# A change to a kernel

A Trainium2 kernel in Tile. Each change is traced through the code before it is run; then its result is given, and at the end why.

## The inputs

From the reference program:

~~~python
D_MODEL = 1024
BATCH = 1
SEQ = 1024
DEPTH = 1
GRID_W = 64
CTX_LEN = 256
RET_HEADS = 4
RET_DK = 128
RET_DV = 128
RET_CHUNK = 128
GLA_HEADS = 4
GLA_DK = 64
GLA_DV = 128
GLA_RANK = 16
GLA_TAU = 16.0
GLA_CHUNK = 64
RET_WIDTH = RET_HEADS * RET_DV
GLA_WIDTH = GLA_HEADS * GLA_DV
D_MIX = RET_WIDTH + GLA_WIDTH
D_FF = 2816
N_MOD = 9
ROPE_BASE = 10000.0
EPS = 1e-6
IN_WIDTHS = (RET_HEADS * RET_DK, RET_HEADS * RET_DK, RET_WIDTH, RET_WIDTH,
             GLA_HEADS * GLA_DK, GLA_HEADS * GLA_DK, GLA_WIDTH, GLA_WIDTH, GLA_RANK, GLA_RANK)
IN_COLS = sum(IN_WIDTHS)
IN_SPLITS = tuple(int(v) for v in np.cumsum(IN_WIDTHS)[:-1])
kernel_name = "hybrid_retention_gla_macaron_dit"
~~~

The reference program's inputs, by name, type and shape:

~~~text
x: float32 [1, 1024, 1024]
c: float32 [1, 1024]
ctx: float32 [1, 256, 1024]
c_ctx: float32 [1024]
ada_w: float32 [1, 1024, 9216]
ada_b: float32 [1, 9216]
norm1_w: float32 [1, 1024]
ffn1_w1: float32 [1, 1024, 2816]
ffn1_w3: float32 [1, 1024, 2816]
ffn1_w2: float32 [1, 2816, 1024]
norm2_w: float32 [1, 1024]
w_in: float32 [1, 1024, 3616]
ret_decay_f: float32 [1, 4]
ret_decay_b: float32 [1, 4]
ret_norm_w: float32 [1, 512]
gla_gate_w_f: float32 [1, 16, 256]
gla_gate_b_f: float32 [1, 256]
gla_gate_w_b: float32 [1, 16, 256]
gla_gate_b_b: float32 [1, 256]
gla_norm_w: float32 [1, 512]
w_out: float32 [1, 1024, 1024]
norm3_w: float32 [1, 1024]
ffn2_w1: float32 [1, 1024, 2816]
ffn2_w3: float32 [1, 1024, 2816]
ffn2_w2: float32 [1, 2816, 1024]
final_norm_w: float32 [1024]
~~~

## The kernel

This version passes the check below. Parts that the changes do not touch are left out, as marked.

~~~python
from contextlib import ExitStack
import numpy as np
import concourse.bass as bass
import concourse.tile as tile
from concourse import mybir
from concourse._compat import with_exitstack
F32 = mybir.dt.float32
F32R = mybir.dt.float32r
AF = mybir.ActivationFunctionType
ALU = mybir.AluOpType
PSUM = bass.MemoryType.PSUM
P = 128
D = 1024
KD = D // P
DFF = 2816
NF = DFF // P
LAT = 1024
CTX = 256
EPS = 1e-6
TGS = ((0, 512), (512, 512), (1024, 256))
ALLTG = (0, 1, 2)
LATTG = (0, 1)
class Trunk:
    def __init__(self, ctx, tc, I, out):
        self.tc, self.nc, self.I, self.out = tc, tc.nc, I, out
        self.ctx = ctx
        self.uid = 0
        self.cp = ctx.enter_context(tc.tile_pool(name="cp", bufs=1))
        self.hp = ctx.enter_context(tc.tile_pool(name="hp", bufs=1))
        self.mixd = self.nc.dram_tensor("mixd", (D, LAT), F32, kind="Internal").ap()
        self.xd = self.nc.dram_tensor("xd", (D, LAT), F32, kind="Internal").ap()
        for n, s in (("cgk", (256, CTX)), ("crk", (512, CTX)), ("cgv", (CTX, 512)), ("crv", (CTX, 512)), ("s0g", (4, P, P)),
                     ("s0r", (4, P, 2, P))):
            setattr(self, n, self.nc.dram_tensor(n, s, F32, kind="Internal").ap())
    def n(self, base):
        self.uid += 1
        return f"{base}_{self.uid}"
    def tile(self, pool, shape, dtype, tag, bufs=1):
        return pool.tile(shape, dtype, tag=tag, name=self.n(tag), bufs=bufs)
    def split(self, src, hi, lo, eng=None):
        nc = self.nc
        nc.scalar.activation(hi, src, AF.Copy)
        (eng or nc.vector).tensor_tensor(out=lo, in0=src, in1=hi.bitcast(F32), op=ALU.subtract)
    def load_w(self, src, pool=None, eng=None):
        nc = self.nc
        wc, nraw, nw = self.ring
        n = src.shape[1]
        raw = self.tile(self.wp, [P, wc], F32, "raw", nraw)[:, :n]
        hi = self.tile(pool or self.wp, [P, wc], F32R, "whi", 1 if pool else nw)[:, :n]
        lo = self.tile(pool or self.wp, [P, wc], F32R, "wlo", 1 if pool else nw)[:, :n]
        with self.tc.high_priority(offset=0 if eng else WPRI):
            nc.sync.dma_start(raw, src)
            self.split(raw, hi, lo, eng)
        return hi, lo
    def mm3(self, ps, wa, xa, start, stop):
        nc = self.nc
        nc.tensor.matmul(ps, wa[0], xa[0], start=start, stop=False)
        nc.tensor.matmul(ps, wa[0], xa[1], start=False, stop=False)
        nc.tensor.matmul(ps, wa[1], xa[0], start=False, stop=stop)
    def consts(self):
        nc, I, cp = self.nc, self.I, self.cp
        self.ones = self.tile(cp, [P, P], F32, "ones")
        nc.vector.memset(self.ones, 1.0)
        self.mhalf = self.tile(cp, [P, 8], F32, "mhalf")
        nc.vector.memset(self.mhalf, -0.5)
        self.ident = self.tile(cp, [P, P], F32, "ident")
        nc.sync.dma_start(self.ident, I["ident"])
        self.cols = self.tile(cp, [P, I["cols"].shape[1]], F32, "cols")
        nc.sync.dma_start(self.cols, I["cols"])
    def cond(self):
        self.mod = [self.tile(self.cp, [P, 72], F32, "modl"), self.tile(self.cp, [P, 40], F32, "modc")]
        self.cs = [self.cond_row("c"), self.cond_row("c_ctx")]
    def cond_row(self, name):
        nc = self.nc
        t = self.tile(self.dp, [P, D], F32, "cond" + name)
        nc.sync.dma_start(t[0:1], self.I[name])
        for o in (0, 512):
            ps = self.psB()
            nc.tensor.matmul(ps, self.ones[0:1, :], t[0:1, o:o + 512], start=True, stop=True)
            nc.scalar.activation(t[:, o:o + 512], ps, AF.Silu)
        return t
    def mod_col(self, j, ctxs, pool=None):
        nc = self.nc
        hs = []
        for o in (0, 512):
            t = self.tile(self.dp, [P, 512], F32, "ada", 3) if pool is None else self.tile(pool, [P, 512], F32, "ada", 5)
            nc.sync.dma_start(t, self.I["adaT"][j, :, o:o + 512])
            hs.append(t)
        w = {1: "norm1_w", 4: "norm2_w", 7: "norm3_w"}.get(j // 8)
        for s in ctxs:
            m = self.mod[s][:, j:j + 1]
            for i, t in enumerate(hs):
                junk = self.tile(self.dp, [P, 512], mybir.dt.bfloat16, "junk", 1)
                nc.vector.tensor_tensor_reduce(out=junk, in0=t, in1=self.cs[s][:, 512 * i:512 * i + 512], scale=1.0,
                                               scalar=m if i else self.col("ada_b")[:, j:j + 1],
                                               op0=ALU.mult, op1=ALU.add, accum_out=m)
            if w:
                nc.vector.tensor_scalar(out=m, in0=m, scalar1=1.0, scalar2=self.col(w)[:, j % 8:j % 8 + 1],
                                        op0=ALU.add, op1=ALU.mult)
            elif j // 8 in (2, 8):
                nc.vector.tensor_scalar(out=m, in0=m, scalar1=0.5, scalar2=None, op0=ALU.mult)
    def mcol(self, m, s=0):
        return self.mod[s][:, 8 * m:8 * m + 8]
    def col(self, name):
        o, n = COLS[name]
        return self.cols[:, o:o + n]
    def scr(self, pool, tag, bufs=2):
        if self.small:
            return self.tile(pool, [P, CTX], F32, {"nacc": "ghi2", "nrb": "ghi2"}.get(tag, "glo2"), 2)
        return self.tile(pool, [P, 512], F32, tag, bufs)
    def rstd(self, xk, n, pool):
        nc = self.nc
        nb = n // P
        acc = self.scr(pool, "nacc", 1)
        for k in range(KD):
            if k == 0:
                nc.scalar.activation(acc[:, :n], xk[k], AF.Square)
            else:
                sq = self.scr(pool, "nsq")
                nc.scalar.activation(sq[:, :n], xk[k], AF.Square)
                nc.vector.tensor_tensor(out=acc[:, :n], in0=acc[:, :n], in1=sq[:, :n], op=ALU.add)
        ps = self.psN()
        for b in range(nb):
            nc.tensor.matmul(ps[:, b:b + 1], acc[:, b * P:(b + 1) * P], self.ones[:, 0:1], start=True, stop=True)
        r = self.tile(pool, [P, 8], F32, "nr", 2)
        nc.vector.tensor_scalar(out=r[:, :nb], in0=ps[:, :nb], scalar1=1.0 / D, scalar2=EPS, op0=ALU.mult, op1=ALU.add)
        nc.gpsimd.tensor_tensor(out=r[:, :nb], in0=r[:, :nb], in1=self.mhalf[:, :nb], op=ALU.pow)
        pr = self.psN()
        for b in range(nb):
            dg = self.tile(pool, [P, P], F32, "ndiag", 1 if self.small else 2)
            nc.vector.tensor_scalar(out=dg, in0=self.ident, scalar1=r[:, b:b + 1], scalar2=None, op0=ALU.mult)
            nc.tensor.matmul(pr[:, b * P:(b + 1) * P], self.ones, dg, start=True, stop=True)
        rb = self.scr(pool, "nrb")
        nc.scalar.copy(rb[:, :n], pr[:, :n])
        return rb[:, :n]
    def norm_k(self, tg, k, a, b, rb, pool):
        nc = self.nc
        n = TGS[tg][1]
        t = self.scr(pool, "nt")[:, :n]
        hi, lo = self.h[tg][k]
        nc.vector.scalar_tensor_tensor(out=t, in0=self.x[tg][k], scalar=a[:, k:k + 1], in1=rb, op0=ALU.mult, op1=ALU.mult)
        nc.scalar.activation(hi, t, AF.Identity, bias=b[:, k:k + 1])
        nc.vector.scalar_tensor_tensor(out=lo, in0=t, scalar=b[:, k:k + 1], in1=hi.bitcast(F32), op0=ALU.add,
                                       op1=ALU.subtract)
    def norm_mod(self, tg, a, b, pool):
        rb = self.rstd(self.x[tg], TGS[tg][1], pool)
        for k in range(KD):
            self.norm_k(tg, k, a, b, rb, pool)
    def alloc_h(self, tgs, pool):
        for tg in tgs:
            n = TGS[tg][1]
            self.h[tg] = [(self.tile(pool, [P, n], F32R, f"hh{tg}{k}"), self.tile(pool, [P, n], F32R, f"hl{tg}{k}"))
                          for k in range(KD)]
    def ffn(self, w1, w3, w2, gates, tgs, last, pool, ws, first, between=None, done=None, after=None):
        nc, I = self.nc, self.I
        g = {}
        def s1(ps, tg):
            n = TGS[tg][1]
            s = self.tile(pool, [P, 512], F32, "silu", 3)
            nc.scalar.activation(s[:, :n], ps[:, :n], AF.Silu)
            return s
        def s3(ps, s, f, tg):
            n = TGS[tg][1]
            nc.vector.tensor_tensor(out=s[:, :n], in0=s[:, :n], in1=ps[:, :n], op=ALU.mult)
            hi = self.tile(pool, [P, n], F32R, f"ghi{tg}", 2)
            lo = self.tile(pool, [P, n], F32R, f"glo{tg}", 2)
            self.split(s[:, :n], hi, lo)
            g[f, tg] = (hi, lo)
        def Y(fs, order, after=None):
            w = [self.load_w(I[w2][f]) for f in fs]
            for tg, o, n in order:
                for m in range(KD):
                    ps = self.psB()
                    for i, f in enumerate(fs):
                        self.mm3(ps[:, :n], [t[:, m * P:(m + 1) * P] for t in w[i]], [t[:, o:o + n] for t in g[f, tg]],
                                 i == 0, i == len(fs) - 1)
                    x = self.x[tg][m][:, o:o + n]
                    nc.vector.scalar_tensor_tensor(out=x, in0=ps[:, :n], scalar=gates[int(tg == 2)][:, m:m + 1],
                                                   in1=x, op0=ALU.mult, op1=ALU.add)
                if after:
                    after(tg, o, n)
        def H(w, tg):
            ps = self.psB() if tg == 2 else self.psA()
            self.proj(w, tg, ps)
            return ps
        def pair(f, tgs):
            w = self.load_w(I[w1][f])
            ss = {tg: s1(H(w, tg), tg) for tg in tgs}
            w = self.load_w(I[w3][f])
            for tg in tgs:
                s3(H(w, tg), ss[tg], f, tg)
        rng = lambda tgs: [(tg, 0, TGS[tg][1]) for tg in tgs]
        for tg in first:
            n = TGS[tg][1]
            pss = [self.psA() for _ in range(4)]
            for k in range(KD):
                for i in range(4):
                    self.mm3(pss[i][:, :n], self.wslice(ws[i], k), self.h[tg][k], k == 0, k == KD - 1)
            for f in range(2):
                s3(pss[2 * f + 1], s1(pss[2 * f], tg), f, tg)
        prev, cur = (0, 1), first
        for f in range(2, NF, 2):
            w = self.load_w(I[w1][f])
            ss = {tg: s1(H(w, tg), tg) for tg in cur}
            if f > 2 and prev:
                Y(prev, rng(cur))
            w = self.load_w(I[w3][f])
            for tg in cur:
                s3(H(w, tg), ss[tg], f, tg)
            if between:
                between(f)
            if f == 2:
                Y(prev, rng(cur))
            pair(f + 1, cur)
            prev = (f, f + 1)
            if f == 2 and cur != tgs:
                rest = [tg for tg in tgs if tg not in cur]
                Y(prev, rng(cur))
                for q in ((0, 1), (2, 3)):
                    for e in q:
                        pair(e, rest)
                    Y(q, rng(rest))
                prev, cur = None, tgs
        if done:
            done()
        Y(prev, last, after)
    def first_w(self, w1, w3, pool, eng=None):
        I = self.I
        return [self.load_w(I[n][f], pool if (n, f) == (w3, 1) else None, eng) for f in range(2) for n in (w1, w3)]
    def load_x(self, pools, tgs):
        nc, I = self.nc, self.I
        for tg in tgs:
            o, n = TGS[tg]
            self.x[tg] = []
            for k in range(KD):
                t = self.tile(pools[tg], [P, n], F32, f"x{tg}{k}")
                src = I["xT"][k * P:(k + 1) * P, o:o + n] if tg < 2 else I["ctxT"][k * P:(k + 1) * P, :]
                nc.sync.dma_start(t, src)
                self.x[tg].append(t)
    def pe_order(self):
        return self.tc.manual_schedule(engines={mybir.EngineType.PE})
    def lg_setup(self):
        nc, I, cp = self.nc, self.I, self.cp2
        x = self.tile(cp, [P, 8], F32, "lgx")
        nc.sync.dma_start(x, I["decay"].broadcast_to([P, 8]))
        e = self.tile(cp, [P, 8], F32, "lge")
        nc.vector.memset(e, float(np.e))
        u = self.tile(cp, [P, 8], F32, "lgu")
        nc.vector.tensor_scalar(out=u, in0=x, scalar1=-1.0, scalar2=None, op0=ALU.mult)
        nc.vector.tensor_tensor(out=u, in0=u, in1=x, op=ALU.min)
        nc.gpsimd.tensor_tensor(out=u, in0=e, in1=u, op=ALU.pow)
        t = self.tile(cp, [P, 8], F32, "lgt")
        nc.vector.tensor_scalar(out=t, in0=u, scalar1=2.0, scalar2=None, op0=ALU.add)
        nc.vector.reciprocal(t, t)
        nc.vector.tensor_tensor(out=u, in0=u, in1=t, op=ALU.mult)
        nc.vector.tensor_tensor(out=t, in0=u, in1=u, op=ALU.mult)
        nc.vector.tensor_scalar(out=e, in0=t, scalar1=1.0 / 19, scalar2=1.0 / 17, op0=ALU.mult, op1=ALU.add)
        for m in (15, 13, 11, 9, 7, 5, 3, 1):
            nc.vector.tensor_tensor(out=e, in0=e, in1=t, op=ALU.mult)
            nc.vector.tensor_scalar(out=e, in0=e, scalar1=1.0 / m, scalar2=None, op0=ALU.add)
        nc.vector.tensor_tensor(out=e, in0=e, in1=u, op=ALU.mult)
        nc.vector.tensor_scalar(out=x, in0=x, scalar1=0.0, scalar2=None, op0=ALU.min)
        nc.vector.scalar_tensor_tensor(out=x, in0=e, scalar=-2.0, in1=x, op0=ALU.mult, op1=ALU.add)
        self.lg = x
        self.kd = {}
        for i, (nm, s, pos) in enumerate((("f", 0, 2), ("f0", 0, 3), ("b", 4, 0), ("b1", 4, 1))):
            t = self.tile(cp, [P, 4], F32, "kd" + nm)
# ... lines 268 to 271 left out
        self.cdec = self.tile(cp, [P, 8], F32, "cdec")
        nc.scalar.activation(self.cdec, x, AF.Exp, scale=float(P))
    def mix_setup(self):
        nc, I, cp = self.nc, self.I, self.cp2
        self.tab = self.tile(cp, [P, POSC + 4], F32, "tab")
        nc.sync.dma_start(self.tab, I["tab"])
        self.lg_setup()
        self.wg = self.tile(cp, [64, 4 * P], F32, "wg")
        nc.vector.memset(self.wg, 0.0)
        wv = self.wg.rearrange("r (h d) -> r h d", h=4)
        for o in (0, 32):
            nc.sync.dma_start(wv[o:o + 16, :, 0:64], I["wgf"].rearrange("r (h d) -> r h d", h=4))
            nc.sync.dma_start(wv[o + 16:o + 32, :, 64:128], I["wgb"].rearrange("r (h d) -> r h d", h=4))
        self.p89Tc = self.tile(cp, [32, CTX], F32, "p89Tc")
        self.p89T = {}
    def masks(self, pool):
        nc = self.nc
        self.msk = {}
        for i, h in enumerate((2, 4, 8, 16)):
            t = self.tile(pool, [P, P], F32, "mskf", 1)
            nc.sync.dma_start(t, self.I["lvlmask"][i])
            m = self.tile(pool, [P, P], mybir.dt.uint8, f"msk{h}")
# ... lines 294 to 296 left out
        for h in (1, 2, 4, 8, 16):
            self.zq[h] = [self.tile(pool, [P, 512], F32, f"z{n}{h}") for n in "qk"]
            for t in self.zq[h]:
                nc.gpsimd.memset(t, 0.0)
    def wslice(self, w, k):
        return [t[:, k * P:(k + 1) * P] for t in w]
    def proj(self, w, tg, ps, ks=tuple(range(KD))):
        n = TGS[tg][1]
        for k in ks:
            self.mm3(ps[:, :n], self.wslice(w, k), self.h[tg][k], k == ks[0], k == ks[-1])
    def load_v(self, pr, gla):
        if gla and pr == 0:
            src, per, width = self.I["wgv0"], 4, 288
        else:
            src, per, width = (self.I["wgv1"] if gla else self.I["wrv"][pr]), 4, 256
        ws = [self.load_w(src[i]) for i in range(src.shape[0])]
        return lambda k: [t[:, (k % per) * width:(k % per + 1) * width] for t in ws[k // per]], width
    def proj_v(self, pr, gla, tgs, vt, pool, dst=None):
        nc = self.nc
        wk, width = self.load_v(pr, gla)
        for tg in tgs:
            n = TGS[tg][1]
            if width > 256:
                pT = self.psB()
            for c in range(n // P):
                ps = self.psA()
                for k in range(KD):
                    hh = [t[:, c * P:(c + 1) * P] for t in self.h[tg][k]]
                    self.mm3(ps[:, :width], hh, wk(k), k == 0, k == KD - 1)
                if dst is None:
                    nc.scalar.copy(vt[:, 4 * tg + c, :], ps[:, :256])
                else:
                    t = self.tile(pool, [P, 256], F32, "ce", 4)
                    nc.scalar.copy(t, ps[:, :256])
                    nc.sync.dma_start(dst[c * P:(c + 1) * P, pr * 256:(pr + 1) * 256], t)
                if width > 256:
                    r = self.tile(pool, [P, 32], F32, "p89", 2)
                    nc.scalar.copy(r, ps[:, 256:288])
                    nc.tensor.transpose(pT[:32, c * P:(c + 1) * P], r, self.ident)
            if width > 256:
                if tg == 2:
                    nc.scalar.copy(self.p89Tc, pT[:32, :n])
                else:
                    if tg == 0:
                        t = self.tile(pool, [64, n], F32, "p89T", 1)
                    self.p89T[tg] = t[32 * tg:32 * tg + 32]
                    nc.scalar.copy(self.p89T[tg], pT[:32, :n])
    def psA(self):
        return self.tile(self.pp, [P, 512], F32, "psa", 4)
    def psB(self):
        return self.tile(self.pp, [P, 512], F32, "psb", 4)
    def dup(self, dst, src, u, n):
        nc = self.nc
        s = src[64 * u:64 * u + 64, :n]
        nc.sync.dma_start(dst[0:64, :n], s)
        nc.sync.dma_start(dst[64:128, :n], s)
    def gates(self, h, p89T, n, pool, step, X, wo=0):
        nc = self.nc
        zp = self.psB()
        nc.tensor.matmul(zp[:, :n], self.wg[wo:wo + 32, h * P:(h + 1) * P], p89T, start=True, stop=True)
        bias = self.col("gla_b")[:, h:h + 1]
        a, gm = self.t2(pool), self.t2(pool)
        nc.scalar.activation(a[:, :n], zp[:, :n], AF.Abs, bias=bias)
        nc.vector.tensor_scalar(out=gm[:, :n], in0=zp[:, :n], scalar1=bias, scalar2=0.0, op0=ALU.add, op1=ALU.min)
        nc.scalar.activation(a[:, :n], a[:, :n], AF.Exp, scale=-1.0)
        nc.scalar.activation(a[:, :n], a[:, :n], AF.Ln, bias=1.0)
        nc.vector.tensor_tensor(out=gm[:, :n], in0=gm[:, :n], in1=a[:, :n], op=ALU.subtract)
        for o in range(0, n, P):
            nc.vector.tensor_tensor_scan(X[:, o:o + P], self.ones, gm[:, o:o + P], X[:, o - 1:o] if o % step else 0.0,
                                         ALU.mult, ALU.add)
        return gm
    def ctx_gla(self, h, pool):
# ... lines 369 to 375 left out
        X, E = self.t2(pool)[:, :n], self.t2(pool)[:, :n]
        gm = self.gates(h, self.p89Tc, n, pool, CTX, X)
        T = self.tile(pool, [P, 1], F32, "cT", 2)
# ... lines 379 to 388 left out
        ps = self.psB()
# ... lines 390 to 409 left out
        ps = self.psB()
# ... lines 411 to 415 left out
    def ctx_k(self, pool):
        nc, I = self.nc, self.I
        def feat(src, dst):
            w = self.load_w(src)
            ps = self.psB()
            self.proj(w, 2, ps)
            t = self.tile(pool, [P, 512], F32, "silu", 3)
            nc.scalar.copy(t[:, :CTX], ps[:, :CTX])
            nc.sync.dma_start(dst, t[:, :CTX])
        for pr in range(2):
            feat(I["wgk"][pr], self.cgk[pr * P:(pr + 1) * P])
        for h in range(4):
            feat(I["wrk"][h], self.crk[h * P:(h + 1) * P])
    def ctx_v(self, pool):
        for pr in range(2):
            self.proj_v(pr, True, (2,), None, pool, self.cgv)
        for pr in range(2):
            self.proj_v(pr, False, (2,), None, pool, self.crv)
    def t2(self, pool):
        return self.tile(pool, [P, 512], F32, "t2", NT2)
    def gate_proj(self, wsrc, pool):
        nc = self.nc
        w = self.load_w(wsrc)
        out = []
        for tg in LATTG:
            ps = self.psA()
            self.proj(w, tg, ps)
            t = self.tile(pool, [P, 512], F32, "sg", 4)
            nc.scalar.activation(t, ps, AF.Silu)
            out.append(t)
        return out
    def finish(self, on, tg, wcol, sg, hb, pool):
# ... lines 448 to 451 left out
        if sg is None:
            t = self.tile(pool, [P, 512], F32, "qk", 8)
# ... lines 454 to 459 left out
    def pow_half(self, r, ss, scale):
        nc = self.nc
        n = r.shape[1]
        nc.vector.tensor_scalar(out=r, in0=ss, scalar1=scale, scalar2=EPS, op0=ALU.mult, op1=ALU.add)
        nc.gpsimd.tensor_tensor(out=r, in0=r, in1=self.mhalf[:, :n], op=ALU.pow)
    def gla_proj_pair(self, pr, pool):
        nc, I = self.nc, self.I
        vt = self.tile(pool, [P, 8, 256], F32, "vt", 2)
        self.proj_v(pr, True, LATTG, vt, pool)
        qk = []
        for nm in ("wgq", "wgk"):
            w = self.load_w(I[nm][pr])
            for tg in LATTG:
                ps = self.psA()
                self.proj(w, tg, ps)
                t = self.tile(pool, [P, 512], F32, "qk", 8)
# ... lines 476 to 478 left out
    def ret_proj(self, h, pool):
        nc, I = self.nc, self.I
        out = {}
        ws = [self.load_w(I[nm][h]) for nm in ("wrq", "wrk")]
        for tg in LATTG:
            rope = self.tile(pool, [P, 2, 512], F32, "rope", 1)
            nc.sync.dma_start(rope, I["rope"][:, :, tg * 512:(tg + 1) * 512])
            for i in range(2):
                ps = self.psA()
                self.proj(ws[i], tg, ps)
                raw = self.tile(pool, [P, 512], F32, "rq", 1)
                nc.scalar.activation(raw, ps, AF.Copy, scale=1.0 if i else float(P) ** -0.5)
                sw = self.tile(pool, [P, 512], F32, "rs", 1)
                for a in range(4):
                    nc.sync.dma_start(sw[32 * a:32 * a + 32], raw[32 * (a ^ 1):32 * (a ^ 1) + 32])
                t = self.tile(pool, [P, 512], F32, "qk", 8)
# ... lines 495 to 499 left out
    def gla_gates(self, h, tg, pool):
        nc = self.nc
        L = self.tile(pool, [P, 512], F32, "L", 2)
# ... lines 503 to 512 left out
        src, o, n = g, 0, 256
# ... lines 514 to 520 left out
    def gla_mix(self, h, vt, qp, kp, sg, pool):
# ... lines 522 to 525 left out
        A, B, g, L, sc, big = {}, {}, {}, {}, {}, {}
        us = slice(64 * u, 64 * u + 64)
        for tg in LATTG:
            A[tg], B[tg] = self.tile(pool, [P, 512], F32, f"A{tg}"), self.tile(pool, [P, 512], F32, f"B{tg}")
# ... lines 530 to 532 left out
        for hs in (1, 2, 4, 8, 16, 32, 64):
            blk = lambda t: t.rearrange("p (n t) -> p n t", t=2 * hs)
            lo, hi = slice(0, hs), slice(hs, 2 * hs)
            for tg in LATTG:
                a, bb = A[tg], B[tg]
                if hs <= 16:
# ... lines 539 to 554 left out
                    elif hs == 1:
                        sc[tg] = self.tile(pool, [P, 512], F32, "sc", 2)
# ... lines 557 to 574 left out
        S = self.tile(pool, [P, 16, P], F32, "S", 1)
# ... lines 576 to 578 left out
        for tg in LATTG:
# ... lines 580 to 594 left out
        U = lambda sl, c: psU[c // 4][sl, (c % 4) * P:(c % 4 + 1) * P]
# ... lines 596 to 600 left out
        for tg in LATTG:
# ... lines 602 to 609 left out
            ss = self.tile(pool, [P, 4], F32, "ss", 2)
            nc.vector.tensor_reduce(out=ss, in_=c3(sq), axis=mybir.AxisListType.X, op=ALU.add)
            r = self.tile(pool, [P, 4], F32, "rr", 2)
# ... lines 613 to 618 left out
    def ret_mix(self, h, vt, q, k, sg, pool):
# ... lines 620 to 622 left out
        dec = self.tile(pool, [P, 4, P], F32, "dec", 1)
# ... lines 624 to 629 left out
        S = self.tile(pool, [P, 16, P], F32, "S", 1).rearrange("p (d c) e -> p d c e", d=2)
# ... lines 631 to 633 left out
        for tg in LATTG:
# ... lines 635 to 640 left out
        for d, tg in ((0, 0), (1, 1), (0, 1), (1, 0)):
# ... lines 642 to 656 left out
        for tg in LATTG:
# ... lines 658 to 677 left out
            st = self.tile(pool, [P, 4, 6], F32, "bst", 2)
            mv = self.tile(pool, [P, 4, 2], F32, "bmv", 2)
# ... lines 680 to 683 left out
            r = self.tile(pool, [P, 4], F32, "rr", 2)
# ... lines 685 to 691 left out
    def lat_phase(self, pool):
        nc, I = self.nc, self.I
        self.masks(pool)
        self.late = {}
        gp, rv = {}, {}
        def gla_in(pr):
            gp[pr] = self.gla_proj_pair(pr, pool)
        def gla(h):
            sg = self.gate_proj(I["wgg"][h], pool)
            self.gla_mix(h, *gp[h // 2], sg, pool)
        def ret_in(pr):
            rv[pr] = self.tile(pool, [P, 8, 256], F32, "vt", 2)
            self.proj_v(pr, False, LATTG, rv[pr], pool)
        def ret(h, gate=True):
            q, k = self.ret_proj(h, pool)
            sg = self.gate_proj(I["wrg"][h], pool) if gate else None
            self.ret_mix(h, rv[h // 2], q, k, sg, pool)
        gla_in(0)
        for h in range(4):
            self.ctx_gla(h, pool)
        for h in range(4):
            self.ctx_ret(h, pool)
        gla(0)
        ret_in(0)
        ret(0)
        gla(1)
        ret(1)
        gla_in(1)
        gla(2)
        gla(3)
        ret_in(1)
        ret(2, False)
        ret(3, False)
        self.late_sg = {h: self.gate_proj(I["wrg"][h], pool) for h in (2, 3)}
    def dump(self, tiles):
        for tg in LATTG:
            o, n = TGS[tg]
            for k in range(KD):
                self.nc.sync.dma_start(self.out[k * P:(k + 1) * P, o:o + n], tiles[tg][k])
    def mixed_in(self, pool):
        nc = self.nc
        for tg in LATTG:
            for k in KORD:
                if (k, tg) in self.late:
                    raw = self.late[k, tg]
                    nc.vector.tensor_tensor(out=raw, in0=raw, in1=self.late_sg[k][tg], op=ALU.mult)
                else:
                    raw = self.tile(self.wp, [P, self.ring[0]], F32, "raw", self.ring[1])[:, :512]
                    nc.sync.dma_start(raw, self.mixd[k * P:(k + 1) * P, tg * 512:(tg + 1) * 512])
                self.split(raw, *self.h[tg][k])
    def mixed_out(self, gcol, after):
        nc, I = self.nc, self.I
        for tg in LATTG:
            for m in range(KD):
                w = self.load_w(I["wo"][m])
                ps = self.psA()
                self.proj(w, tg, ps, KORD)
                x = self.x[tg][m]
                nc.vector.scalar_tensor_tensor(out=x, in0=ps, scalar=gcol[:, m:m + 1], in1=x, op0=ALU.mult, op1=ALU.add)
            after(tg)
    def final(self, tg, o, n, pool):
        nc = self.nc
        xs = [t[:, o:o + n] for t in self.x[tg]]
        rb = self.rstd(xs, n, pool)
        c = tg * 512 + o
        for k in range(KD):
            t = self.tile(pool, [P, 512], F32, "no", 8)
            nc.vector.scalar_tensor_tensor(out=t[:, :n], in0=xs[k], scalar=self.col("final_norm_w")[:, k:k + 1],
                                           in1=rb, op0=ALU.mult, op1=ALU.mult)
            nc.sync.dma_start(self.out[k * P:(k + 1) * P, c:c + n], t[:, :n])
    def run(self, stop=None):
        nc, tc = self.nc, self.tc
        S = {}
        def opn(name, side="left"):
            S[name] = tc.tile_pool(name=name, bufs=1, reuse_waits="tile", side=side)
            return S[name].__enter__()
        def cls(name):
            S[name].__exit__(None, None, None)
        self.small = False
        self.pp = self.ctx.enter_context(self.tc.tile_pool(name="pp", bufs=1, space=PSUM, reuse_waits="tile"))
        self.wp, self.ring = opn("wp"), (D, 3, 3)
        self.consts()
        self.x, self.h = {}, {}
        hc, xc, xp = opn("hc", "right"), opn("xc", "right"), opn("xp", "right")
        self.dp = opn("dp", "right")
        f1 = opn("f1w")
        n1 = opn("n1")
        self.psN = self.psB
        self.load_x((xp, xp, xc), (0,))
        self.cond()
        self.alloc_h((0, 1), self.hp)
        self.alloc_h((2,), hc)
        rb = self.rstd(self.x[0], 512, n1)
        for k in range(KD):
            self.mod_col(8 + k, (0,), n1)
            self.mod_col(k, (0,), n1)
            self.norm_k(0, k, self.mcol(1), self.mcol(0), rb, n1)
            if k == 0:
                ws = self.first_w("w11", "w13", f1, nc.gpsimd)
        self.load_x((xp, xp, xc), (1, 2))
        self.norm_mod(1, self.mcol(1), self.mcol(0), n1)
        cls("n1")
        f1 = opn("f1")
        todo = [(8 * m + k, (0,)) for m in (2,) for k in range(KD)]
        todo += [(8 * m + k, (1,)) for k in range(KD) for m in (1, 0)]
        todo += [(16 + k, (1,)) for k in range(KD)]
        todo += [(8 * m + k, (0, 1) if m < 5 else (0,)) for m in (4, 3, 5, 7, 6, 8) for k in range(KD)]
        todo.reverse()
        def between(f):
            for _ in range(32 if f == 2 else 6):
                if todo:
                    with tc.high_priority(offset=-LOWPRI):
                        self.mod_col(*todo.pop())
            if f == 2:
                self.small = True
                self.psN = self.psB
                self.norm_mod(2, self.mcol(1, 1), self.mcol(0, 1), f1)
                self.psN = self.psA
                self.small = False
        def done():
            cls("dp")
            self.n2 = opn("n2")
        def after(tg, o, n):
            s = int(tg == 2)
            self.alloc_h((tg,), hc if s else self.hp)
            if tg == 1:
                self.ctx_k(f1)
            self.norm_mod(tg, self.mcol(4, s), self.mcol(3, s), self.n2)
            for k in range(KD if not s else 0):
                c = TGS[tg][0]
                nc.sync.dma_start(self.xd[k * P:(k + 1) * P, c:c + n], self.x[tg][k])
        self.psN = self.psA
        last = [(2, 0, 256), (0, 0, 512), (1, 0, 512)]
        self.ffn("w11", "w13", "w12", [self.mcol(2, 0), self.mcol(2, 1)], ALLTG, last, f1, ws, LATTG, between, done,
                 after)
        cls("n2"), cls("f1"), cls("f1w"), cls("wp"), cls("xp"), cls("xc")
        self.wp, self.ring = opn("wp"), (1152, 2, 2)
        self.cp2 = opn("cp2")
        self.mix_setup()
        mc = opn("mc")
        self.ctx_v(mc)
        cls("mc"), cls("hc")
        mx = opn("mx")
        self.lat_phase(mx)
        self.alloc_h((0, 1), self.hp)
        self.mixed_in(mx)
        cls("mx"), cls("cp2"), cls("wp")
        self.wp, self.ring = opn("wp"), (D, 3, 3)
        xp = opn("xp")
        self.x = {}
        for tg in LATTG:
            o, n = TGS[tg]
            self.x[tg] = [self.tile(xp, [P, n], F32, f"x{tg}{k}") for k in range(KD)]
            for k in range(KD):
                nc.sync.dma_start(self.x[tg][k], self.xd[k * P:(k + 1) * P, o:o + n])
        n3 = opn("n3")
        self.psN = self.psB
        self.mixed_out(self.mcol(5), lambda tg: (self.alloc_h((tg,), self.hp),
                                                 self.norm_mod(tg, self.mcol(7), self.mcol(6), n3)))
        f2w = opn("f2w")
        ws = self.first_w("w21", "w23", f2w)
        f2 = opn("f2")
        self.psN = self.psA
        last = [(0, 0, 512), (1, 0, 256), (1, 256, 256)]
        self.ffn("w21", "w23", "w22", [self.mcol(8)], LATTG, last, f2, ws, LATTG,
                 after=lambda tg, o, n: self.final(tg, o, n, n3))
        cls("f2"), cls("f2w"), cls("n3"), cls("xp"), cls("wp")
NT2 = 5
POSC = 6 * P
WPRI = 200
LOWPRI = 600
KORD = (0, 4, 1, 5, 6, 7, 2, 3)
COLS = {}
_o = 0
for _n, _w in (("ada_b", 72), ("norm1_w", 8), ("norm2_w", 8), ("norm3_w", 8), ("final_norm_w", 8),
               ("ret_norm_w", 4), ("gla_norm_w", 4), ("gla_b", 4)):
    COLS[_n] = (_o, _w)
    _o += _w
@with_exitstack
def trunk(ctx, tc, I, out, stop=None):
    Trunk(ctx, tc, I, out).run(stop)
def layout(inputs):
    g = {k: np.ascontiguousarray(v) for k, v in inputs.items()}
    c = np.ascontiguousarray
    A = {}
    A["xT"] = c(g["x"][0].T)
    A["ctxT"] = c(g["ctx"][0].T)
    A["c"] = c(g["c"].reshape(1, D))
    A["c_ctx"] = c(g["c_ctx"].reshape(1, D))
    A["adaT"] = c(g["ada_w"][0].T).reshape(72, P, D)
    def cols(v):
        return v.reshape(-1, P).T
    bf, bb = (g[f"gla_gate_b_{d}"][0].reshape(4, 64) for d in "fb")
    g["gla_b"] = np.concatenate([bf, bb], axis=1)
    A["cols"] = c(np.concatenate([cols(g[n].reshape(-1)) for n in COLS], axis=1))
    for i in (1, 2):
        for j in (1, 3):
            w = g[f"ffn{i}_w{j}"][0].reshape(KD, P, NF, P).transpose(2, 1, 0, 3)
            A[f"w{i}{j}"] = c(w).reshape(NF, P, D)
        A[f"w{i}2"] = g[f"ffn{i}_w2"][0].reshape(NF, P, D)
    w = g["w_in"][0]
    parts = np.split(w, np.cumsum([512] * 4 + [256] * 2 + [512] * 2), axis=1)
    def chunks(m):
        return c(m.reshape(KD, P, -1, P).transpose(2, 1, 0, 3)).reshape(-1, P, D)
    for nm, i in (("wrq", 0), ("wrk", 1), ("wrg", 3), ("wgq", 4), ("wgk", 5), ("wgg", 7)):
        A[nm] = chunks(parts[i])
    def vpack(m, per):
        kk = -(-KD // per)
        m = m.reshape(KD, P, m.shape[1])
        m = np.concatenate([m, np.zeros((kk * per - KD,) + m.shape[1:], m.dtype)], axis=0)
        m = m.reshape(kk, per, P, -1).transpose(0, 2, 1, 3).reshape(kk, P, -1)
        return c(m)
    A["wrv"] = np.stack([vpack(parts[2][:, i * 256:(i + 1) * 256], 4) for i in range(2)])
    A["wgv0"] = vpack(np.concatenate([parts[6][:, :256], parts[8]], axis=1), 4)
    A["wgv1"] = vpack(parts[6][:, 256:], 4)
    A["wo"] = chunks(g["w_out"][0])
    A["wgf"], A["wgb"] = g["gla_gate_w_f"][0], g["gla_gate_w_b"][0]
    A["decay"] = c(np.concatenate([g["ret_decay_f"][0], g["ret_decay_b"][0]])).reshape(1, 8)
    j, i = np.arange(P)[:, None], np.arange(P)[None, :]
    full = np.ones((P, 1))
    A["tab"] = c(np.concatenate([np.maximum(i - j, 0), np.maximum(j - i, 0), full * (i + 1), full * (P - i),
                                 i >= j, j >= i, j, j + P, P - 1 - j, 2 * P - 1 - j], axis=1).astype(np.float32))
    lv = [(i // (2 * h) == j // (2 * h)) & (i // h != j // h) for h in (2, 4, 8)] + [i // 16 != j // 16]
    A["lvlmask"] = c(np.stack(lv).astype(np.float32))
    tok = np.arange(LAT)
    d = np.arange(P)
    fr = (10000.0 ** (-np.arange(32) / 32)).astype(np.float32)[d % 32]
    pos = np.where(d[:, None] < 64, tok[None, :] // 64, tok[None, :] % 64).astype(np.float32)
    ang = (pos * fr[:, None]).astype(np.float64)
    sgn = np.where(d % 64 < 32, -1.0, 1.0)[:, None]
    A["rope"] = c(np.stack([np.cos(ang), np.sin(ang) * sgn], axis=1).astype(np.float32))
    A["ident"] = np.eye(P, dtype=np.float32)
    return A
def kernel(**inputs):
    import concourse.bacc as bacc
    from concourse.bass_utils import run_bass_kernel_spmd
    nc = bacc.Bacc("TRN2", target_bir_lowering=False, num_devices=1)
    arrays = layout(inputs)
    I = {k: nc.dram_tensor(f"in_{k}", v.shape, F32, kind="ExternalInput").ap() for k, v in arrays.items()}
    out = nc.dram_tensor("out_xT", (D, LAT), F32, kind="ExternalOutput").ap()
    with tile.TileContext(nc) as tc:
        trunk(tc, I, out)
    r = run_bass_kernel_spmd(nc, [{f"in_{k}": v for k, v in arrays.items()}], core_ids=[0])
    return np.ascontiguousarray(r.results[0]["out_xT"].T).reshape(1, LAT, D)
~~~

## The check

Each version is built for the chip and then run in the instruction-level simulator with its race detector on. The run must end, and the outputs must be finite and agree with the reference within bounds. A version can fail by a data race, a semaphore race, a deadlock, NaN or inf, wrong values, a read of memory that it has not written, or a refusal by the build. The simulator fills memory that was never written with NaN and refuses most reads of bytes that still belong to an earlier tile. Tile gives a tile its slot at its first write; tiles of one tag take their slots in the order in which the code first writes them, while other ready work may be reordered; a deadlock over slots is found when the kernel is built.

## Change 1, to the kernel above

~~~diff
--- before.py
+++ after.py
@@ -75,7 +75,7 @@
         t = self.tile(self.dp, [P, D], F32, "cond" + name)
         nc.sync.dma_start(t[0:1], self.I[name])
         for o in (0, 512):
-            ps = self.psB()
+            ps = self.psA()
             nc.tensor.matmul(ps, self.ones[0:1, :], t[0:1, o:o + 512], start=True, stop=True)
             nc.scalar.activation(t[:, o:o + 512], ps, AF.Silu)
         return t
@@ -83,7 +83,7 @@
         nc = self.nc
         hs = []
         for o in (0, 512):
-            t = self.tile(self.dp, [P, 512], F32, "ada", 3) if pool is None else self.tile(pool, [P, 512], F32, "ada", 5)
+            t = self.tile(pool, [P, 512], F32, "ada", 4) if pool and o else self.tile(self.dp, [P, 512], F32, "ada", 3)
             nc.sync.dma_start(t, self.I["adaT"][j, :, o:o + 512])
             hs.append(t)
         w = {1: "norm1_w", 4: "norm2_w", 7: "norm3_w"}.get(j // 8)
@@ -108,7 +108,7 @@
         if self.small:
             return self.tile(pool, [P, CTX], F32, {"nacc": "ghi2", "nrb": "ghi2"}.get(tag, "glo2"), 2)
         return self.tile(pool, [P, 512], F32, tag, bufs)
-    def rstd(self, xk, n, pool):
+    def rstd(self, xk, n, pool, eng=None, one=False):
         nc = self.nc
         nb = n // P
         acc = self.scr(pool, "nacc", 1)
@@ -118,14 +118,14 @@
             else:
                 sq = self.scr(pool, "nsq")
                 nc.scalar.activation(sq[:, :n], xk[k], AF.Square)
-                nc.vector.tensor_tensor(out=acc[:, :n], in0=acc[:, :n], in1=sq[:, :n], op=ALU.add)
+                (eng or nc.vector).tensor_tensor(out=acc[:, :n], in0=acc[:, :n], in1=sq[:, :n], op=ALU.add)
         ps = self.psN()
         for b in range(nb):
             nc.tensor.matmul(ps[:, b:b + 1], acc[:, b * P:(b + 1) * P], self.ones[:, 0:1], start=True, stop=True)
         r = self.tile(pool, [P, 8], F32, "nr", 2)
         nc.vector.tensor_scalar(out=r[:, :nb], in0=ps[:, :nb], scalar1=1.0 / D, scalar2=EPS, op0=ALU.mult, op1=ALU.add)
         nc.gpsimd.tensor_tensor(out=r[:, :nb], in0=r[:, :nb], in1=self.mhalf[:, :nb], op=ALU.pow)
-        pr = self.psN()
+        pr = ps if one else self.psN()
         for b in range(nb):
             dg = self.tile(pool, [P, P], F32, "ndiag", 1 if self.small else 2)
             nc.vector.tensor_scalar(out=dg, in0=self.ident, scalar1=r[:, b:b + 1], scalar2=None, op0=ALU.mult)
@@ -151,7 +151,7 @@
             n = TGS[tg][1]
             self.h[tg] = [(self.tile(pool, [P, n], F32R, f"hh{tg}{k}"), self.tile(pool, [P, n], F32R, f"hl{tg}{k}"))
                           for k in range(KD)]
-    def ffn(self, w1, w3, w2, gates, tgs, last, pool, ws, first, between=None, done=None, after=None):
+    def ffn(self, w1, w3, w2, gates, tgs, last, pool, ws, first, between=None, done=None, after=None, prep=None):
         nc, I = self.nc, self.I
         g = {}
         def s1(ps, tg):
@@ -190,12 +190,21 @@
             for tg in tgs:
                 s3(H(w, tg), ss[tg], f, tg)
         rng = lambda tgs: [(tg, 0, TGS[tg][1]) for tg in tgs]
+        def first_k(pss, ids, tg, k):
+            for i in ids:
+                self.mm3(pss[i], self.wslice(ws[i], k), self.h[tg][k], k == 0, k == KD - 1)
         for tg in first:
-            n = TGS[tg][1]
-            pss = [self.psA() for _ in range(4)]
+            pss = [self.psB() if tg else self.psA() for _ in range(4)]
+            late = 3 if prep and tg == 0 else 0
+            if prep:
+                prep(tg, -1)
             for k in range(KD):
-                for i in range(4):
-                    self.mm3(pss[i][:, :n], self.wslice(ws[i], k), self.h[tg][k], k == 0, k == KD - 1)
+                if prep:
+                    prep(tg, k)
+                first_k(pss, range(2) if k < late else range(4), tg, k)
+                if k + 1 == late:
+                    for kk in range(late):
+                        first_k(pss, range(2, 4), tg, kk)
             for f in range(2):
                 s3(pss[2 * f + 1], s1(pss[2 * f], tg), f, tg)
         prev, cur = (0, 1), first
@@ -227,12 +236,12 @@
     def first_w(self, w1, w3, pool, eng=None):
         I = self.I
         return [self.load_w(I[n][f], pool if (n, f) == (w3, 1) else None, eng) for f in range(2) for n in (w1, w3)]
-    def load_x(self, pools, tgs):
+    def load_x(self, pools, tgs, ks=tuple(range(KD))):
         nc, I = self.nc, self.I
         for tg in tgs:
             o, n = TGS[tg]
-            self.x[tg] = []
-            for k in range(KD):
+            self.x.setdefault(tg, [])
+            for k in ks:
                 t = self.tile(pools[tg], [P, n], F32, f"x{tg}{k}")
                 src = I["xT"][k * P:(k + 1) * P, o:o + n] if tg < 2 else I["ctxT"][k * P:(k + 1) * P, :]
                 nc.sync.dma_start(t, src)
@@ -304,8 +313,10 @@
         n = TGS[tg][1]
         for k in ks:
             self.mm3(ps[:, :n], self.wslice(w, k), self.h[tg][k], k == ks[0], k == ks[-1])
-    def load_v(self, pr, gla):
-        if gla and pr == 0:
+    def load_v(self, pr, gla, tgs):
+        if gla and pr == 0 and tgs == (2,):
+            src, per, width = self.I["wgv0c"], 3, 288
+        elif gla and pr == 0:
             src, per, width = self.I["wgv0"], 4, 288
         else:
             src, per, width = (self.I["wgv1"] if gla else self.I["wrv"][pr]), 4, 256
@@ -313,7 +324,7 @@
         return lambda k: [t[:, (k % per) * width:(k % per + 1) * width] for t in ws[k // per]], width
     def proj_v(self, pr, gla, tgs, vt, pool, dst=None):
         nc = self.nc
-        wk, width = self.load_v(pr, gla)
+        wk, width = self.load_v(pr, gla, tgs)
         for tg in tgs:
             n = TGS[tg][1]
             if width > 256:
@@ -326,7 +337,7 @@
                 if dst is None:
                     nc.scalar.copy(vt[:, 4 * tg + c, :], ps[:, :256])
                 else:
-                    t = self.tile(pool, [P, 256], F32, "ce", 4)
+                    t = self.tile(pool, [P, 512], F32, "silu", 3)[:, :256]
                     nc.scalar.copy(t, ps[:, :256])
                     nc.sync.dma_start(dst[c * P:(c + 1) * P, pr * 256:(pr + 1) * 256], t)
                 if width > 256:
@@ -772,26 +783,34 @@
         self.wp, self.ring = opn("wp"), (D, 3, 3)
         self.consts()
         self.x, self.h = {}, {}
-        hc, xc, xp = opn("hc", "right"), opn("xc", "right"), opn("xp", "right")
+        xp = opn("xp", "right")
         self.dp = opn("dp", "right")
-        f1 = opn("f1w")
+        f1w = opn("f1w")
+        I = self.I
+        f1 = opn("f1")
         n1 = opn("n1")
         self.psN = self.psB
-        self.load_x((xp, xp, xc), (0,))
         self.cond()
+        self.load_x((xp, xp, None), (0,))
         self.alloc_h((0, 1), self.hp)
-        self.alloc_h((2,), hc)
-        rb = self.rstd(self.x[0], 512, n1)
-        for k in range(KD):
-            self.mod_col(8 + k, (0,), n1)
-            self.mod_col(k, (0,), n1)
-            self.norm_k(0, k, self.mcol(1), self.mcol(0), rb, n1)
-            if k == 0:
-                ws = self.first_w("w11", "w13", f1, nc.gpsimd)
-        self.load_x((xp, xp, xc), (1, 2))
-        self.norm_mod(1, self.mcol(1), self.mcol(0), n1)
-        cls("n1")
-        f1 = opn("f1")
+        ws = []
+        rb = {}
+        def prep(tg, k):
+            if k < 0:
+                if tg == 0:
+                    rb[0] = self.rstd(self.x[0], 512, n1)
+                return
+            if tg == 0:
+                self.mod_col(8 + k, (0,), n1)
+                self.mod_col(k, (0,), n1)
+            self.norm_k(tg, k, self.mcol(1), self.mcol(0), rb[tg], n1)
+            if tg == 0 and k < 3:
+                for n, f in ((("w11", 0), ("w13", 0)), (("w11", 1),), (("w13", 1),))[k]:
+                    ws.append(self.load_w(I[n][f], f1w if (n, f) == ("w13", 1) else None, nc.gpsimd))
+            if tg == 0:
+                self.load_x((xp, xp, None), (1,), (k,))
+            if tg == 0 and k == KD - 1:
+                rb[1] = self.rstd(self.x[1], 512, n1)
         todo = [(8 * m + k, (0,)) for m in (2,) for k in range(KD)]
         todo += [(8 * m + k, (1,)) for k in range(KD) for m in (1, 0)]
         todo += [(16 + k, (1,)) for k in range(KD)]
@@ -803,6 +822,10 @@
                     with tc.high_priority(offset=-LOWPRI):
                         self.mod_col(*todo.pop())
             if f == 2:
+                cls("n1")
+                self.hc = opn("hc")
+                self.load_x((None, None, self.hc), (2,))
+                self.alloc_h((2,), self.hc)
                 self.small = True
                 self.psN = self.psB
                 self.norm_mod(2, self.mcol(1, 1), self.mcol(0, 1), f1)
@@ -810,32 +833,30 @@
                 self.small = False
         def done():
             cls("dp")
-            self.n2 = opn("n2")
+            self.n2 = opn("n2", "right")
         def after(tg, o, n):
             s = int(tg == 2)
-            self.alloc_h((tg,), hc if s else self.hp)
+            self.alloc_h((tg,), self.hc if s else self.hp)
             if tg == 1:
                 self.ctx_k(f1)
             self.norm_mod(tg, self.mcol(4, s), self.mcol(3, s), self.n2)
             for k in range(KD if not s else 0):
                 c = TGS[tg][0]
                 nc.sync.dma_start(self.xd[k * P:(k + 1) * P, c:c + n], self.x[tg][k])
-        self.psN = self.psA
         last = [(2, 0, 256), (0, 0, 512), (1, 0, 512)]
         self.ffn("w11", "w13", "w12", [self.mcol(2, 0), self.mcol(2, 1)], ALLTG, last, f1, ws, LATTG, between, done,
-                 after)
-        cls("n2"), cls("f1"), cls("f1w"), cls("wp"), cls("xp"), cls("xc")
+                 after, prep)
+        cls("n2"), cls("xp")
+        self.cp2 = opn("cp2", "right")
+        self.mix_setup()
+        self.ctx_v(f1)
+        cls("hc"), cls("f1"), cls("f1w"), cls("wp")
         self.wp, self.ring = opn("wp"), (1152, 2, 2)
-        self.cp2 = opn("cp2")
-        self.mix_setup()
-        mc = opn("mc")
-        self.ctx_v(mc)
-        cls("mc"), cls("hc")
         mx = opn("mx")
         self.lat_phase(mx)
         self.alloc_h((0, 1), self.hp)
         self.mixed_in(mx)
-        cls("mx"), cls("cp2"), cls("wp")
+        cls("mx"), cls("wp"), cls("cp2")
         self.wp, self.ring = opn("wp"), (D, 3, 3)
         xp = opn("xp")
         self.x = {}
@@ -903,6 +924,7 @@
         return c(m)
     A["wrv"] = np.stack([vpack(parts[2][:, i * 256:(i + 1) * 256], 4) for i in range(2)])
     A["wgv0"] = vpack(np.concatenate([parts[6][:, :256], parts[8]], axis=1), 4)
+    A["wgv0c"] = vpack(np.concatenate([parts[6][:, :256], parts[8]], axis=1), 3)
     A["wgv1"] = vpack(parts[6][:, 256:], 4)
     A["wo"] = chunks(g["w_out"][0])
     A["wgf"], A["wgb"] = g["gla_gate_w_f"][0], g["gla_gate_w_b"][0]
~~~

### Trace

1. Hunks in order.
- `cond_row`: PSUM tag `psb` becomes `psa`, four tiles in all.
- `mod_col`: first half goes to `dp` `ada` (3), second half to `n1` `ada` (4, was 5).
- `rstd`: new `eng`, `one`, both defaulted.
- `ffn`: new `prep`, `first_k`, `late`; the tg 1 group uses `psb`.
- `load_x`: `ks` and `setdefault`.
- `load_v`/`proj_v`: `wgv0c` with per 3; `ce` becomes `silu`.
- `run`: `f1` opened under `n1`; `xc` gone; `hc` opened on the left in `between(2)`; `n2` and `cp2` on the right; `ctx_v(f1)` runs before the old `wp` closes.
- `layout`: adds `wgv0c`.

2. `cond_row` takes 2 × 2 = 4 `psa` tiles, each read by a Silu. The four `pss` of tg 0 follow on the same tag and wait for those reads. Nothing holds a slot beyond its Silu.

3. `mod_col`: with `pool=n1`, o=0 evaluates `pool and o` to 0, so `dp`; o=512 takes `n1`. `pool=None` always takes `dp`, whose tag already had 3 slots. Both halves are read by the two reduces and then released. `accum_out=m` chaining is unchanged.

4. `first_k` by hand, tg 0, late=3. k=0: prep loads w11[0] and w13[0]; i=0,1 run with start. k=1: w11[1] appended; i=0,1. k=2: w13[1] appended; i=0,1, then `k + 1 == late` runs i=2,3 for kk=0,1,2, with start at kk=0. k=3..7: i=0..3, stop at 7. Each of the four sums gets all eight k once, in order. `ws` ends as w11[0], w13[0], w11[1], w13[1], the order that `s3(pss[2 * f + 1], s1(pss[2 * f], tg))` expects. Is `ws[2]` indexed too soon? It is first indexed at k=2, when four entries exist.

5. Can the four groups clear each other's bits? The Trainium skill's PSUM page says a `first_mm` clears its whole 2 KiB bank in the written quadrants. Each `pss` tile is [P,512] fp32, exactly one bank, so the interleaved groups occupy different banks.

6. Weight slots: `wp` has three `whi`, three `wlo`; the fourth weight goes to `f1w`. Three held plus one apart fits. `raw` cycles over three, each freed after its split. The next `load_w` for f=2 waits for the last `ws[0]` matmul of tg 1, which needs no later weight. No cycle.

7. `psb` slots: `rstd(x[0])` takes two, `rstd(x[1])` in `prep(0, 7)` takes two, then tg 1 takes four. The rstd tiles are first written before the `pss` ones in code order, and end at the r computation and the `nc.scalar.copy`. At `rstd(x[1])` the `pss` of tg 0 hold only `psa`. Does an rstd tile ever wait behind an open tg 1 group? In `between(2)` it comes after tg 1's `s1`/`s3`, which free those banks. `psN` becomes `psA` at the end of `between(2)`, before any `after`.

8. Producers before readers. `prep(0, k)` writes columns 8+k and k, then `norm_k(0, k)`. `load_x(..., (1,), (k,))` appends x[1][k]; at k=7 the list has eight entries and then `rstd(self.x[1], ...)` reads them. `rb[0]` and `rb[1]` occupy the two `nrb` slots. `norm_k(1, k)` writes h[1][k] just before its matmuls. x[2] and h[2] are created in `between(2)`, ahead of `norm_mod(2)` and of tg 2's first use in `pair(e, rest)`. The 32 popped `todo` items supply all ctx columns m=1,0,2 first.

9. Second `ffn` call: `prep=None` gives late=0, so `k + 1 == late` never holds and range(4) is used. tg 1 on `psb` is free there; tg 0 and 1 are both 512 wide, so `pss[i]` without `[:, :n]` is right.

10. Pool nesting. Left: cp, hp, wp, f1w, f1, n1; `cls("n1")` then hc on top. Right: xp, dp; dp closed then n2; n2, xp closed; cp2. Final left closes are hc, f1, f1w, wp, a correct stack order. Tiles added to `f1` while n1 or hc lies above are like `f1w`, whose tile came after `n1` opened in the passing code. hc reuses n1's bytes; both n1's last use, `norm_k(1, 7)`, and tg 1's rstd precede it in the code, and `reuse_waits="tile"` orders the bytes.

11. Space in bytes. cp about 1984, hp 65536, wp 36864, f1w 8192. f1: silu 6144, g0/g1 16384, g2 4096, nr 64, ndiag 512, p89 256 = 27456. Left base 140032.
- n1: 2048+4096+64+1024+4096+4096+8192 = 23616; right xp 32768 + dp 15360. Total 211776.
- hc: x 8192 + h 16384 = 24576; total 212736.
- n2: 15424 replaces dp 15360; total 212800.
The skill's SBUF page leaves about 208 KiB, 212992. The margin is small; the passing code reached 212544 in its n2 phase. It fits by count, though a small hidden allocation could upset it.

12. After ffn: cp2 (tab 3088, wg 2048, p89Tc 1024 and small ones) fits where xp was 32768. Its writes follow the release of the x tiles on their bytes; the `xd` stores read x before that.

13. `ctx_v(f1)`: ring width 1024. `wgv0c` rows are 3·288 = 864, three chunks, three `whi` slots. 4·288 = 1152 would not fit, which the `tgs == (2,)` test avoids. `vpack(…, 3)`: kk=3, one zero block, reshape (3,3,P,288). k=0 reads chunk 0 at 0; k=4 chunk 1 at 288; k=7 chunk 2 at 288:576, real data. The latent call passes (0, 1), so it uses `wgv0` in the 1152 ring. `silu[:, :256]` is copied, then stored by DMA, with three rotating slots. `self.p89Tc` exists because `mix_setup` runs first. h[2] stays in hc until after `ctx_v`.

14. `mix_setup` and the latent phase read cp2 until `cls("cp2")`, which comes after mx and wp on the other side; nothing in cp2 is read later in the printed lines. The omitted lines of ctx_gla, ctx_ret, gla_mix, ret_mix, masks and the rest are not judged.

15. Engine legality: gpsimd touches only SBUF in `split`; `eng` in `rstd` is never passed, so VectorE stays. `one` stays False.

16. Weighing: no step leaves a fault. The riskiest new access is the x[2] load into hc over n1's bytes, closed by `reuse_waits="tile"` and the earlier n1 uses; the riskiest resource is SBUF, just under the limit. The forecast is a pass, with a build refusal for space as the main alternative.

Verdict before the run: it passes the check (chance of passing: 82 in 100).

### Result

The version passed the check.

## Why change 1 passed

A near version deadlocked:

~~~text
DeadlockException: Deadlock detected!
Tile psa_126_432 (needed by I-433, InstMatmult from kernel.py::138) is waiting for a slot of tag 'psa' of pool 'pp' (bufs=4); all of that tag's slots are held by psa_70_205, psa_71_206, psa_72_207, psa_73_208.
Tile whi_182_775 (needed by I-778, InstActivation from kernel.py::42) is waiting for a slot of tag 'whi' of pool 'wp' (bufs=3); all of that tag's slots are held by whi_81_238, whi_84_244, whi_93_284.
Tile raw_390_1340 (needed by I-1343, InstDMACopy from kernel.py::52) is waiting for a slot of tag 'raw' of pool 'wp' (bufs=3); all of that tag's slots are held by raw_181_774, raw_188_834, raw_387_1334.
[cut]
~~~

From that version to this one (the hunks that bear on the fault; 5 others are left out):

~~~diff
--- before.py
+++ after.py
@@ -208,26 +194,18 @@
             for i in ids:
                 self.mm3(pss[i], self.wslice(ws[i], k), self.h[tg][k], k == 0, k == KD - 1)
-        pss = {0: [self.psA() for _ in range(4)]}
-        for k in range(KD + LAG):
-            if k < KD:
+        for tg in first:
+            pss = [self.psB() if tg else self.psA() for _ in range(4)]
+            late = 3 if prep and tg == 0 else 0
+            if prep:
+                prep(tg, -1)
+            for k in range(KD):
                 if prep:
-                    prep(0, k)
-                for kk, ids in {0: ((0, (0, 1)),), 1: ((1, (0, 1)), (0, (2, 3)), (1, (2, 3)))}.get(k, ((k, range(4)),)):
-                    first_k(pss[0], ids, 0, kk)
-            if k >= LAG:
-                if k == LAG:
-                    if prep:
-                        prep(1, -1)
-                    pss[1] = [self.psB() for _ in range(2)]
-                if prep:
-                    prep(1, k - LAG)
-                first_k(pss[1], range(2), 1, k - LAG)
-        for f in range(2):
-            s3(pss[0][2 * f + 1], s1(pss[0][2 * f], 0), f, 0)
-        pss[1] += [self.psB() for _ in range(2)]
-        for k in range(KD):
-            first_k(pss[1], (2, 3), 1, k)
-        for f in range(2):
-            s3(pss[1][2 * f + 1], s1(pss[1][2 * f], 1), f, 1)
+                    prep(tg, k)
+                first_k(pss, range(2) if k < late else range(4), tg, k)
+                if k + 1 == late:
+                    for kk in range(late):
+                        first_k(pss, range(2, 4), tg, kk)
+            for f in range(2):
+                s3(pss[2 * f + 1], s1(pss[2 * f], tg), f, tg)
         prev, cur = (0, 1), first
         for f in range(2, NF, 2):
@@ -816,21 +794,24 @@
         self.load_x((xp, xp, None), (0,))
         self.alloc_h((0, 1), self.hp)
-        rb = {0: self.rstd(self.x[0], 512, n1, one=True)}
-        self.pm = self.psB()
         ws = []
+        rb = {}
         def prep(tg, k):
             if k < 0:
-                rb[1] = self.rstd(self.x[1], 512, n1, nc.gpsimd, True)
+                if tg == 0:
+                    rb[0] = self.rstd(self.x[0], 512, n1)
                 return
             if tg == 0:
-                self.mod_col(8 + k, (0,))
-                self.shift_col(k, n1)
+                self.mod_col(8 + k, (0,), n1)
+                self.mod_col(k, (0,), n1)
             self.norm_k(tg, k, self.mcol(1), self.mcol(0), rb[tg], n1)
-            if tg == 0 and k < 2:
-                ws.extend(self.load_w(I[n][k], f1w if (n, k) == ("w13", 1) else None, nc.gpsimd) for n in ("w11", "w13"))
-            if tg == 0 and k == 1:
-                self.load_x((xp, xp, None), (1,))
+            if tg == 0 and k < 3:
+                for n, f in ((("w11", 0), ("w13", 0)), (("w11", 1),), (("w13", 1),))[k]:
+                    ws.append(self.load_w(I[n][f], f1w if (n, f) == ("w13", 1) else None, nc.gpsimd))
+            if tg == 0:
+                self.load_x((xp, xp, None), (1,), (k,))
+            if tg == 0 and k == KD - 1:
+                rb[1] = self.rstd(self.x[1], 512, n1)
         todo = [(8 * m + k, (0,)) for m in (2,) for k in range(KD)]
-        todo += [(8 + k, (1,)) for k in range(KD)]
+        todo += [(8 * m + k, (1,)) for k in range(KD) for m in (1, 0)]
         todo += [(16 + k, (1,)) for k in range(KD)]
         todo += [(8 * m + k, (0, 1) if m < 5 else (0,)) for m in (4, 3, 5, 7, 6, 8) for k in range(KD)]
@@ -863,5 +844,4 @@
                 c = TGS[tg][0]
                 nc.sync.dma_start(self.xd[k * P:(k + 1) * P, c:c + n], self.x[tg][k])
-        self.psN = self.psA
         last = [(2, 0, 256), (0, 0, 512), (1, 0, 512)]
         self.ffn("w11", "w13", "w12", [self.mcol(2, 0), self.mcol(2, 1)], ALLTG, last, f1, ws, LATTG, between, done,
~~~

The riskiest place is `rstd` of token group 1 while group 0's four sums are open. They fill all four `psa` slots until `s1`/`s3` read them. This version removes `self.psN = self.psA` before `ffn`, so `self.psN = self.psB` still holds, and it calls `rb[1] = self.rstd(self.x[1], 512, n1)` only after `norm_k` of group 0 at k = 7.

The near version keeps psA and calls `prep(1, -1)` at k == LAG = 3. Counting names from psa_73 puts `rstd`'s PSUM tile at 126: psa_126_432, waiting on psa_70 to psa_73, the four tiles of `pss[0]`.

Code and slot rule close the cycle. `norm_k(1, 0)` comes before `norm_k(0, 4)` in the code, and both take tag `nt` of `n1`. Tiles of one tag are first written in code order, so `h[0][4]` waits for `rb[1]`, `rb[1]` for psa_126, and psa_126 for sums that need `h[0][4]`. The message shows the psa link; the `nt` link is derived from the code. The held whi_81, whi_84 and whi_93 are w11[0], w13[0] and w11[1], still needed by group 1. Either protection alone would likely suffice (not run).

On a chip. No chip run of this version is shown, and a pass in the simulator leaves that open.

The trace in hindsight. The forecast was right. Step 7 decided it: at `rstd(x[1])` the `pss` of tg 0 "hold only psa", while `rstd` draws psb. Step 8 gives the order in which x[1] is complete. The trace did not test the `nt` ring, where `norm_k` of the two groups could lock; the loop `for tg in first` in `ffn` keeps group 0's eight ahead of group 1's. Step 11's sums recount to 211776, 212736 and 212800, just under the limit of about 208 KiB; the build settles the doubt about space. Step 14 leaves the unprinted lines unjudged.

To carry over. When a PSUM-using helper is moved into a loop with open accumulation groups, check which tag it draws from at that moment, and whether a shared ring such as `nt` makes the open groups' remaining inputs wait behind that helper's result.
